# A change to a kernel

A Trainium2 kernel in raw Bass. Each change is traced through the code before it is run; then its result is given, and at the end why.

## The inputs

From the reference program:

~~~python
D_MODEL = 1024
BATCH = 1
SEQ = 256
DEPTH = 1
DEC_BATCH = 8
DEC_SEQ = 1
PAST_LEN = 1024
PAGE_SIZE = 128
POOL_WINDOWS = (2, 4, 8, 16)
POOL_GROUPS = len(POOL_WINDOWS)
POOL_GDIM = D_MODEL // 16
POOL_W = POOL_GROUPS * POOL_GDIM
POOL_BUF = max(POOL_WINDOWS) - 1
HEAD_DIM = 64
ATT_HEADS = D_MODEL // 128
ATT_W = ATT_HEADS * HEAD_DIM
MOBA_BLOCK = 256
MOBA_TOPK = 3
MOBA_QCHUNK = 32
DN_HEADS = D_MODEL // 256
DN_DK = 64
DN_DV = 64
DN_W = DN_HEADS * DN_DV
DN_CHUNK = 64
CONV_W = 4
MIX_W = POOL_W + ATT_W + DN_W
D_FF = -(-8 * D_MODEL // (3 * 256)) * 256
N_MOD = 6
IN_SPLITS = (POOL_W, ATT_W, ATT_W, ATT_W, DN_W, DN_W, DN_W, DN_W, DN_HEADS, DN_HEADS)
IN_COLS = sum(IN_SPLITS)
NORM_EPS = 1e-6
kernel_name = 'hybrid_pool_moba_gdn_decode_step'
~~~

The reference program's inputs, by name, type and shape:

~~~text
x_prompt: float32 [1, 256, 1024]
x_sample: float32 [8, 1, 1024]
cache_k: float32 [1, 80, 128, 8, 64]
cache_v: float32 [1, 80, 128, 8, 64]
state_pool: float32 [1, 8, 15, 256]
state_conv: float32 [1, 8, 3, 768]
state_delta: float32 [1, 8, 4, 64, 64]
page_table: int32 [8, 8]
c_prompt: float32 [1, 1024]
c_sample: float32 [8, 1024]
norm1_w: float32 [1, 1024]
ada_w: float32 [1, 1024, 6144]
ada_b: float32 [1, 6144]
w_in: float32 [1, 1024, 2824]
pool_w: float32 [1, 4, 64, 64]
pool_scale: float32 [1, 256]
q_norm_w: float32 [1, 64]
k_norm_w: float32 [1, 64]
conv_w: float32 [1, 4, 768]
a_log: float32 [1, 4]
dt_bias: float32 [1, 4]
dn_norm_w: float32 [1, 64]
w_out: float32 [1, 1024, 1024]
norm2_w: float32 [1, 1024]
w_gate: float32 [1, 1024, 2816]
w_up: float32 [1, 1024, 2816]
w_down: float32 [1, 2816, 1024]
~~~

## The kernel

This version passes the check below. Parts that the changes do not touch are left out, as marked.

~~~python
from contextlib import ExitStack
import concourse.bass as bass
from concourse import mybir
F32 = mybir.dt.float32
F32R = mybir.dt.float32r
I32 = mybir.dt.int32
ALU = mybir.AluOpType
ACT = mybir.ActivationFunctionType
AX = mybir.AxisListType.X
P = 128
EPS = 1e-6
FAR = 1.0e30
MOBA_BLOCK = 256
TOPK = 3
WINDOWS = (2, 4, 8, 16)
RING = 5
PARTS = 3
SLOT = 2048
def build(nc, x_prompt, x_sample, cache_k, cache_v, state_pool, state_conv, state_delta, page_table,
# ... lines 20 to 23 left out
    _, T, D = x_prompt.shape
    NS = x_sample.shape[0]
    NPHYS, PAGE, H, HD = cache_k.shape[1:]
    NPG = page_table.shape[1]
    POOLW = state_pool.shape[3]
# ... lines 29 to 33 left out
    NT = T + NS
    NC = 1 + NS
    DC = D // P
    TT = T // P
    AW = H * HD
    AC = AW // P
    PCH = POOLW // P
    GC = GH * DV // P
    QC0, KC0, VC0 = PCH, PCH + AC, PCH + 2 * AC
    CV0 = PCH + 3 * AC
    CVN = CW3 // P
    Z0 = CV0 + CVN
    PJ = Z0 + GC
    FC = DFF // P
    NB = NPG * PAGE // MOBA_BLOCK
    PPB = MOBA_BLOCK // PAGE
    SCALE = float(HD) ** -0.5
    assert T == 2 * P and T <= MOBA_BLOCK and PAGE == P and D == DC * P and HD == DK == DV == 64
    assert PJ * P + 2 * GH == w_in.shape[2] and PJ == FC and NS * NPG * H == 512 and AW == 512
    IW = SLOT // DC
    PGI = SLOT // AW
# ... lines 55 to 64 stand in the diff
            stream.append(("win", n))
        elif st == "A":
            stream += [("ada", 2 * n), ("ada", 2 * n + 1)]
        elif st == "K":
# ... lines 69 to 71 left out
    win_order = [n for st, n in ORDER if st == "W"]
    def out_count(j):
        return 2 * win_order.index(j // 2) + j % 2 + 1
    stream += [("wout", i) for i in range(D // IW)]
    for i in range(DFF // IW):
        stream += [("gate", i), ("up", i)]
    DKT = [(a, min(a + DC, FC)) for a in range(0, FC, DC)]
    stream += [("down", (i, j)) for i in range(D // IW) for j in range(len(DKT))]
    split = stream[stream.index(("wout", 0)):]
    place = {it: (n % RING, n // RING) for n, it in enumerate(stream)}
    ctx = ExitStack()
    with ctx:
        sb = lambda name, shape, dt=F32: ctx.enter_context(nc.sbuf_tensor(name, shape, dt))
        mixers = ExitStack()
        tmp = lambda name, shape, dt=F32: mixers.enter_context(nc.sbuf_tensor(name, shape, dt))
        sems = {}
        def sem(name):
            if name not in sems:
                sems[name] = ctx.enter_context(nc.semaphore(name))
            return sems[name]
        ring = sb("ring", [P, RING, SLOT])
        x_nat = sb("x_nat", [P, TT + 1, D])
        xT = sb("xT", [P, DC, NT])
        hT = sb("hT", [P, DC, NT])
        mixT = sb("mixT", [P, DC, NT])
        modT = sb("modT", [P, 6 * DC, NC])
        scA = sb("scA", [P, DC, NC])
        constT = sb("constT", [P, 96])
        rbc = sb("rbc", [P, 4, NT])
        ident = sb("ident", [P, P])
        ones = sb("ones", [P, P])
        nat8 = sb("nat8", [NS, 3, AW])
        vnat = sb("vnat", [P, TT, AW])
        eps = sb("eps", [P, 2])
        table = sb("table", [1, NS * NPG], I32)
        S2 = sb("S2", [P, GC, DV])
        sv = sb("sv", [P, 3, GC, NS])
# ... lines 109 to 115 stand in the diff
        R_Q = R_CW + (NCV + 1) * CVN
        NR = R_Q + 3
        proj = tmp("proj", [P, PJ, NT])
        cv = tmp("cv", [P, CVN, NT])
# ... lines 120 to 126 left out
        sel8 = tmp("sel8", [2 * AC, AC, P])
        selh = sel8[0:GH, 0:GC, :]
        headsum = tmp("headsum", [P, AC, 2 * AC])
        selc = tmp("selc", [P, NS, 32])
        dm8 = tmp("dm8", [P, H])
        vn = tmp("vn", [P, TT, GH * DV])
        rcnt = tmp("rcnt", [P, PCH, T])
        wba = tmp("wba", [P, DC, 2 * GH])
        poolw = tmp("poolw", [P, PCH, 64])
        gcol = tmp("gcol", [GH, 4])
# ... lines 137 to 142 stand in the diff
        w_a, w_b = w_ab[:, 0:512], w_ab[:, 512:1024]
# ... lines 144 to 150 stand in the diff
        smpT = tmp("smpT", [P, 2, 2, 3 * P])
        sm, pT = smpT[:, 0, :, :], smpT[:, 1, :, :]
        st4 = tmp("st4", [P, 2, 8])
        ab = smpT[0:GH, :, :, :].rearrange("p a b c -> p (a b c)")[:, 0:5 * NT].rearrange("p (a t) -> p a t", a=5)
# ... lines 155 to 162 left out
        sq4 = mats[:, 2:4, :, :, :].rearrange("p a n h i -> p (a n h i)")[:, 0:AC * NT].rearrange("p (c t) -> p c t", c=AC)
# ... lines 164 to 174 left out
        pdT = tmp("pdT", [P, PCH, NT])
# ... lines 176 to 179 left out
        a_hi = sb("a_hi", [P, DC, NT], F32R)
        a_lo = sb("a_lo", [P, DC, NT], F32R)
        w_hi = sb("w_hi", [P, PARTS, SLOT], F32R)
# ... lines 183 to 186 left out
        bank = [ctx.enter_context(nc.psum_tensor(f"bank{i}", [P, 512], F32)) for i in range(8)]
# ... lines 188 to 230 left out
        def _(pe):
            def opened(name, b, readers=1):
                if frees[b]:
                    pe.wait_ge(bank_free[b], frees[b])
                fills[b] += 1
                frees[b] += readers
                assert name not in filled, name
                filled[name] = (b, fills[b])
                freed_by[name] = frees[b]
                return bank[b]
            def closed(ins, name):
                ins.then_inc(bank_full[filled[name][0]], 1)
            def mm(out, lhsT, rhs, start=True, stop=True):
                return pe.matmul(out, lhsT, rhs, start=start, stop=stop, skip_group_check=True)
# ... lines 245 to 247 left out
            closed(pe.transpose(b[:, 0:NR], rows[0:NR, :], ident[0:NR, 0:NR]), "rowsT")
            pe.wait_ge(sem("c_silu"), 1)
            b = opened("cT", 3)
            for c in range(DC):
                last = pe.transpose(b[:, c * NC:(c + 1) * NC], c_nat[:, c * P:(c + 1) * P], ident[32:32 + NC, 32:32 + NC])
            closed(last, "cT")
            pe.wait_ge(sem("x_in"), 16 * (TT + 1))
            for c in range(DC):
                b = opened(f"xT{c}", 4 + c % 4)
                for r in range(TT):
                    pe.transpose(b[:, r * P:(r + 1) * P], x_nat[:, r, c * P:(c + 1) * P], ident[:, :])
                closed(pe.transpose(b[:, T:NT], x_nat[0:NS, TT, c * P:(c + 1) * P], ident[0:NS, 0:NS]), f"xT{c}")
            def ada(j):
                b = opened(f"ada{j}", 3)
                for n in range(2):
                    slot = arrived(pe, ("ada", 2 * j + n)).rearrange("p (k n) -> p k n", k=DC)
                    for kk in range(2):
                        for g in range(4):
                            k = 2 * g + kk
                            last = mm(b[32 * g:32 * g + 32, n * IW:(n + 1) * IW], cT[:, k, :], slot[:, k, :],
                                      kk == 0, kk == 1)
                    if n == 0:
                        used_up(last, ("ada", 2 * j), "pe_read")
                closed(last, f"ada{j}")
                read_by(f"ada{j}", ("ada", 2 * j + 1))
            def ada_turn(j):
                pe.wait_ge(sem("ada_rows"), j + 1)
                b = opened(f"adaT{j}", 3)
# ... lines 276 to 294 stand in the diff
                    j = 2 * item + n
                    b = opened(f"proj{j}", n)
                    for k in range(DC):
                        last = mm(b[:, 0:NT], slot[:, k, n * P:(n + 1) * P], hT[:, k, :], k == 0, k == DC - 1)
                    closed(last, f"proj{j}")
                read_by(f"proj{j}", ("win", item))
            def head_sums(name, ready, src, b_):
                pe.wait_ge(sem(ready), 1)
                b = opened(name, b_)
                for c in range(AC):
                    last = mm(b[0:2 * AC, 0:NT], headsum[:, c, :], src(c), c == 0, c == AC - 1)
                closed(last, name)
            def head_spread(name, ready, row, banks):
                pe.wait_ge(sem(ready), 1)
                for c in range(AC):
                    b = opened(f"{name}{c}", banks[c % len(banks)])
                    closed(mm(b[:, 0:NT], sel8[:, c, :], rbc[0:2 * AC, row, :]), f"{name}{c}")
            def to_rows8(name, ready, c0, n=1):
                pe.wait_ge(sem(ready), n)
                b = opened(name, 2)
                for c in range(AC):
                    last = pe.transpose(b[0:NS, c * P:(c + 1) * P], proj[:, c0 + c, T:NT], ident[:, :])
# ... lines 317 to 321 left out
            def kv_rows(name, c0, ready, n):
                pe.wait_ge(sem(ready), n)
                for r in range(TT):
                    b = opened(f"{name}{r}", 2 + r)
                    for c in range(AC):
# ... lines 327 to 359 left out
            def pool_maps():
                pe.wait_ge(sem("pool_diff"), 1)
                pe.wait_ge(sem("poolw_in"), 16 * 2 * PCH)
# ... lines 363 to 571 left out
            def page_values(q):
                if q == 0:
                    pe.wait_ge(sem("p_ready"), 1)
# ... lines 575 to 596 left out
            go = {
                "W": project, "BA": lambda _: decay_inputs(), "CEXT": lambda _: cached_rows(), "A": ada_pair,
                "QSUM": lambda _: head_sums("qss", "q_sq", lambda c: mixT[:, c, :], 2),
                "KSUM": lambda _: head_sums("kss", "k_sq", lambda c: mixT[:, AC + c, :], 2),
                "DSUM": lambda _: head_sums("dss", "d_sq", lambda c: sq4[:, c, :], 4),
                "QNORM": lambda _: head_spread("qn", "q_rec", 0, (2, 3)),
                "KNORM": lambda _: head_spread("kn", "k_rec", 1, (2, 3)),
                "DNORM": lambda _: head_spread("dn", "d_rec", 2, (4, 5, 6, 7)),
                "QR": lambda _: to_rows8("q8", "q_done", QC0), "QB": q_spread,
                "KR": lambda _: to_rows8("k8", "k_done", KC0),
                "VR": lambda _: to_rows8("v8", "proj_out", VC0, out_count(VC0 + AC - 1)),
                "KROW": lambda _: kv_rows("krow", KC0, "k_done", 1),
                "VROW": lambda _: kv_rows("vrow", VC0, "proj_out", out_count(VC0 + AC - 1)),
                "GN": lambda _: dn_heads(), "GC": lambda _: dn_cumulate(), "GBC": lambda _: dn_spread(),
                "ROWS": lambda _: dn_rows(), "KK": lambda _: dn_products(), "TI": lambda _: dn_first(),
                "L": dn_inner, "M": dn_outer, "TAILS": lambda _: tails(), "POOL": lambda _: pool_maps(),
                "S": lambda _: att_start(), "H": att_head, "HE": lambda _: att_out(H - 1),
                "UA": lambda _: dn_values(), "UB": lambda _: state("state1", 0, 5, "vn", 1),
                "UC": lambda _: dn_carry(), "UD": lambda _: dn_out(), "XA": lambda _: step_old(),
                "XB": lambda _: step_spread(), "XC": lambda _: step_new(), "XD": lambda _: out_sums(),
                "OWN": lambda _: own_scores(), "DMAX": lambda _: spread_max(), "DEXP": lambda _: denominators(),
                "V": page_values, "VE": lambda _: page_end(),
            }
            for st, n in ORDER:
                if st in go:
                    go[st](n)
            def parts(item):
                n = split.index(item)
                pe.wait_ge(sem("w_split"), n + 1)
                return [w[:, n % PARTS, :].rearrange("p (k n) -> p k n", n=IW) for w in (w_hi, w_lo)]
            def mm3(out, w, k, cols, acts, ka, start, stop):
                mm(out, w[0][:, k, cols], acts[0][:, ka, :], start, False)
                mm(out, w[0][:, k, cols], acts[1][:, ka, :], False, False)
                return mm(out, w[1][:, k, cols], acts[0][:, ka, :], False, stop)
            def parts_read(item, name):
# ... lines 632 to 637 stand in the diff
                    j = 2 * i + n
                    b = opened(f"out{j}", 2 * (i % 2) + n)
                    for k in range(DC):
# ... lines 641 to 648 stand in the diff
                    for n in range(2):
# ... lines 650 to 655 stand in the diff
            pe.wait_ge(sem("hidden"), FC)
            for i in range(D // IW):
                for n in range(2):
                    opened(f"down{2 * i + n}", 4 * (i % 2) + n)
                for m, (k0, k1) in enumerate(DKT):
                    w = parts(("down", (i, m)))
                    for n in range(2):
                        for k in range(k0, k1):
                            last = mm3(bank[4 * (i % 2) + n][:, 0:NT], w, k - k0, slice(n * P, (n + 1) * P),
# ... lines 665 to 674 left out
            for r in range(TT + 1):
                m = P if r < TT else NS
                for hlf in range(2):
                    b = opened(f"y{r}{hlf}", 2 + 4 * (r % 2) + hlf)
                    for c in range(4):
                        last = pe.transpose(b[0:m, c * P:(c + 1) * P], xT[:, 4 * hlf + c, r * P:r * P + m], ident[:, :])
                    closed(last, f"y{r}{hlf}")
        @block.vector
        def _(v):
            step = order(v, "dve_step")
            def tt(out, a, b_, op):
                return v.tensor_tensor(out, a, b_, op)
            def bc(ap, shape):
                return ap.to_broadcast(shape)
            def inc(ins, name):
                ins.then_inc(sem(name), 1)
            step(v.memset(cT[:, :, :], 0.0))
            v.memset(eps[:, 0:1], EPS)
            step(v.memset(eps[:, 1:2], 1.0))
# ... lines 694 to 698 left out
            freed(v.tensor_copy(cT[:, :, 0:NC], b[:, 0:DC * NC].rearrange("p (c r) -> p c r", c=DC)), "cT")
            v.wait_ge(bank_free[3], frees_at("cT"))
            v.sem_inc(sem("cT_made"), 1)
# ... lines 702 to 714 stand in the diff
                dst = modT[:, 4 * j:4 * j + 4, :]
                freed(v.tensor_reduce(dst, seen, AX, ALU.add), f"adaT{j}")
                v.wait_ge(bank_free[filled[f"adaT{j}"][0]], frees_at(f"adaT{j}"))
                step(tt(dst, dst, bc(constT[:, 4 * j:4 * j + 4].unsqueeze(2), [P, 4, NC]), ALU.add))
            def modulation(sc, wrow):
# ... lines 720 to 744 stand in the diff
            def head_norm(name, c0, row, done):
                for c in range(AC):
                    b = full(v, f"{name}{c}")
                    last = v.scalar_tensor_tensor(out=proj[:, c0 + c, :], in0=proj[:, c0 + c, :],
# ... lines 749 to 752 left out
                v.sem_inc(sem(done), 1)
            def rows8(name, n, done):
# ... lines 755 to 757 left out
                v.sem_inc(sem(done), 1)
            def k_item(q, hf):
                slot = arrived(v, ("k", (q, hf)))
                v.wait_ge(sem("qb"), q + 1)
                ins = tt(prod[:, :].rearrange("p (k n) -> p k n", k=PGI), slot.rearrange("p (k n) -> p k n", k=PGI),
                         bc(qb[:, q % 2:q % 2 + 1, :], [P, PGI, AW]), ALU.mult)
                used_up(ins, ("k", (q, hf)), "keys_read")
                v.wait_ge(*released[("k", (q, hf))])
                o = (q * NPG + hf * PGI) * H
                ins = v.tensor_reduce(s_all[:, o:o + PGI * H], prod[:, :].rearrange("p (g d) -> p g d", d=HD), AX, ALU.add)
# ... lines 768 to 774 left out
            def att_mask(h):
                b = full(v, f"S{h}")
                freed(tt(sm[:, h % 2, :], b[:, 0:3 * P], cmask[:, :, :].rearrange("p a k -> p (a k)"), ALU.add), f"S{h}")
                v.wait_ge(bank_free[filled[f"S{h}"][0]], frees_at(f"S{h}"))
# ... lines 779 to 835 left out
            def pool_maps(_):
                v.wait_ge(sem("proj_out"), out_count(PCH - 1))
# ... lines 838 to 985 left out
            def step_old(_):
# ... lines 987 to 990 left out
                step(tt(sv[:, 1, :, :], cv[:, 2 * GC:3 * GC, T:NT], sv[:, 0, :, :], ALU.subtract))
                step(tt(sv[:, 0, :, :], sv[:, 1, :, :], bgs[:, 0, :, :], ALU.mult))
                vd = P1[:, :, :, :].rearrange("p n h i -> p (n h i)").rearrange("p (q c w) -> p q c w", q=NS, c=GC)
                for c in range(GC):
                    last = tt(vd[:, :, c, :], bc(i64[:, :].unsqueeze(1), [P, NS, DV]),
                              bc(sv[:, 0, c, :].unsqueeze(2), [P, NS, DV]), ALU.mult)
                inc(last, "vdiag")
                for c in range(GC):
                    tt(Ss[:, :, c, :], Ss[:, :, c, :], bc(bgs[:, 1, c, :].unsqueeze(2), [P, NS, DV]), ALU.mult)
            def step_spread(_):
                for n in range(2):
                    b = full(v, f"vbc{n}")
                    hq = NS // 2
                    for c in range(GC):
                        last = tt(Sx[:, n * hq:(n + 1) * hq, c, :],
                                  b[:, :].rearrange("p (q c w) -> p q c w", q=hq, c=GC)[:, :, c, :],
                                  bc(cv[:, GC + c, T + n * hq:T + (n + 1) * hq].unsqueeze(2), [P, hq, DV]), ALU.mult)
                    freed(last, f"vbc{n}")
                v.wait_ge(bank_free[7], frees_at("vbc1"))
                inc(tt(x_nat[:, 0, :], x_nat[:, 0, :], x_nat[:, 1, :], ALU.add), "Snew")
            def step_new(_):
                b = full(v, "qS")
                freed(v.tensor_copy(pdT[:, :, T:NT], b[:, 0:GC * NS].rearrange("p (c q) -> p c q", c=GC)), "qS")
                v.wait_ge(bank_free[4], frees_at("qS"))
                v.sem_inc(sem("o_done"), 1)
            def out_norm(_):
                v.wait_ge(sem("rooto"), 2)
                step(v.reciprocal(rbc[:, 0:GC, :], rbc[:, 0:GC, :]))
                step(v.scalar_tensor_tensor(out=pdT[:, :, :].rearrange("p c t -> p (c t)"),
                                            in0=pdT[:, :, :].rearrange("p c t -> p (c t)"),
# ... lines 1021 to 1027 stand in the diff
                inc(tt(own8[:, 1, :].rearrange("p (q h) -> p q h", h=H), bc(ident[0:NS, 0:NS].unsqueeze(2), [NS, NS, H]),
                       bc(own8[:, 0, 0:H].unsqueeze(1), [NS, NS, H]), ALU.mult), "own_diag")
                b = full(v, "own")
                freed(v.tensor_copy(sm64[:, 2, :, :].rearrange("p q h -> p (q h)"), b[:, 0:NS * H]), "own")
                b = full(v, "gsum")
# ... lines 1033 to 1043 stand in the diff
                freed(v.tensor_reduce(tokmax[:, :], b[:, :].rearrange("p (n t) -> p n t", n=4), AX, ALU.max), "sT")
                v.wait_ge(bank_free[4], frees_at("sT"))
                v.wait_ge(sem("tails_out"), 64)
                for n in range(4):
                    last = v.tensor_scalar(w_a[:, n * P:(n + 1) * P], ident[:, :], tokmax[:, n:n + 1], None, ALU.mult)
                inc(last, "max_diag")
            def spread_max(_):
                b = full(v, "pmax")
                freed(tt(paged(w_b), paged(b[:, :]), bc(c4.unsqueeze(2), [P, NS * NB, PPB, H]), ALU.add), "pmax")
                v.wait_ge(bank_free[5], frees_at("pmax"))
                step(v.tensor_reduce(sm64[:, 0, :, :], queried(w_b).rearrange("p q n h -> p q h n"), AX, ALU.max))
                step(tt(sm64[:, 1, :, :], sm64[:, 0, :, :], sm64[:, 2, :, :], ALU.max))
                tt(sm64[:, 3, :, :], sm64[:, 2, :, :], sm64[:, 1, :, :], ALU.subtract)
# ... lines 1057 to 1063 stand in the diff
                b = full(v, "den")
                freed(v.tensor_reduce(sm64[:, 4, :, :], queried(b[:, :]).rearrange("p q n h -> p q h n"), AX, ALU.add), "den")
                v.wait_ge(bank_free[6], frees_at("den"))
                step(tt(sm64[:, 4, :, :], sm64[:, 4, :, :], sm64[:, 3, :, :], ALU.add))
                step(v.reciprocal(sm64[:, 4, :, :], sm64[:, 4, :, :]))
                tt(sm64[:, 5, :, :], sm64[:, 3, :, :], sm64[:, 4, :, :], ALU.mult)
                inc(tt(pP.rearrange("p (q n) m -> p q n m", q=NS)[:, :, :, 0:H], queried(w_b),
                       bc(sm64[:, 4, :, :].unsqueeze(2), [P, NS, NPG, H]), ALU.mult), "p_ready")
            def page_values(q):
# ... lines 1073 to 1077 left out
                freed(tt(stg[:, q % 2, :].rearrange("p (h d) -> p h d", d=HD), b[:, :].rearrange("p (h d) -> p h d", d=HD),
                         bc(dm8[:, :].unsqueeze(2), [P, H, HD]), ALU.mult), f"pv{q}")
                v.wait_ge(bank_free[4 + q % 2], frees_at(f"pv{q}"))
                v.sem_inc(sem("pv_masked"), 1)
            def mix_low(_):
                v.wait_ge(sem("mix_hi"), 1)
                inc(tt(a_lo[:, :, 0:T], mixT[:, :, 0:T], a_hi[:, :, 0:T], ALU.subtract), "mix_lo")
            def page_end(_):
# ... lines 1086 to 1090 left out
                for c in range(AC):
                    last = v.tensor_reduce(mixT[:, PCH + c, T:NT],
                                           b[:, c * P:(c + 1) * P].rearrange("p (g r) -> p r g", g=4)[:, 0:NS, :], AX, ALU.add)
# ... lines 1094 to 1102 left out
            go = {
# ... lines 1104 to 1113 left out
                "A": mod_reduce, "V": page_values, "VE": page_end,
                "MX": mix_low,
            }
            for st, n in ORDER:
                if st in go:
                    go[st](n)
            def residual(name, j, gate, done):
                b = full(v, name)
                m = gate * DC + j
                v.scalar_tensor_tensor(out=xT[:, j, 0:T], in0=b[:, 0:T], scalar=modT[:, m, 0:1], in1=xT[:, j, 0:T],
                                       op0=ALU.mult, op1=ALU.add)
                freed(tt(sv[:, 0, 0, :], b[:, T:NT], modT[:, m, 1:NC], ALU.mult), name)
                v.wait_ge(bank_free[filled[name][0]], frees_at(name))
                inc(tt(xT[:, j, T:NT], xT[:, j, T:NT], sv[:, 0, 0, :], ALU.add), done)
                v.wait_ge(sem(done), j + 1)
            def w_low(n):
                item = split[n]
                c = width(item)
                v.wait_ge(sem("w_high"), n + 1)
                if n >= PARTS:
                    v.wait_ge(*part_free[split[n - PARTS]])
                used_up(tt(w_lo[:, n % PARTS, 0:c], arrived(v, item)[:, 0:c], w_hi[:, n % PARTS, 0:c], ALU.subtract),
                        item, "w_split")
            v.wait_ge(sem("mix_hi"), 2)
            inc(tt(a_lo[:, :, T:NT], mixT[:, :, T:NT], a_hi[:, :, T:NT], ALU.subtract), "mix_lo")
            done = 0
            for n in range(PARTS):
                w_low(n)
            at = PARTS
            for j in range(DC):
                residual(f"out{j}", j, 2, "x1")
                if j % 2 and at < D // IW + 2:
# ... lines 1146 to 1154 stand in the diff
                own = hidden[:, f % 2, :]
                freed(tt(own, rbc[:, f % 4, :], b[:, 0:NT], ALU.mult), f"up{f}")
                v.wait_ge(bank_free[filled[f"up{f}"][0]], frees_at(f"up{f}"))
                step(v.tensor_copy(hid_hi[:, f, :], own))
                inc(tt(hid_lo[:, f, :], own, hid_hi[:, f, :], ALU.subtract), "hidden")
            n0 = D // IW
            for n in range(at, len(split) + 2):
                if n < len(split):
                    w_low(n)
                kind, i = split[n - 2]
                if kind == "up":
                    for f in (2 * i, 2 * i + 1):
                        hide(f)
                if kind == "down" and i[1] == len(DKT) - 1:
# ... lines 1169 to 1179 left out
        def _(a):
            step = order(a, "act_step")
            def inc(ins, name):
                ins.then_inc(sem(name), 1)
# ... lines 1184 to 1189 left out
            for g in range(2 * PCH):
# ... lines 1191 to 1195 left out
            for c in range(1, DC, 2):
                b = full(a, f"xT{c}")
                freed(a.activation(xT[:, c, :], b[:, 0:NT], ACT.Copy), f"xT{c}")
# ... lines 1199 to 1202 left out
            inc(a.activation(hT[:, :, :], xT[:, :, :], ACT.Square), "sq1")
            def ada_rows(j):
                b = full(a, f"ada{j}")
                if j:
                    full(a, f"adaT{j - 1}")
# ... lines 1208 to 1216 stand in the diff
                    b = full(a, nm)
# ... lines 1218 to 1224 stand in the diff
                    b = full(a, f"proj{j}")
                    freed(a.activation(proj[:, j, :], b[:, 0:NT], ACT.Copy), f"proj{j}")
                    a.wait_ge(bank_free[n], frees_at(f"proj{j}"))
                    a.sem_inc(sem("proj_out"), 1)
            def q_copy(q):
# ... lines 1230 to 1232 left out
                freed(a.activation(qb[:, q % 2, :], b[:, :], ACT.Copy), f"qb{q}")
                a.wait_ge(bank_free[2], frees_at(f"qb{q}"))
                a.sem_inc(sem("qb"), 1)
            def take(name, dst, rows_, cols, done):
                b = full(a, name)
                freed(a.activation(dst, b[0:rows_, 0:cols], ACT.Copy), name)
                a.wait_ge(bank_free[filled[name][0]], frees_at(name))
                a.sem_inc(sem(done), 1)
# ... lines 1241 to 1246 left out
            def att_pT(h):
# ... lines 1248 to 1255 left out
                freed(a.activation(pT[:, h % 2, :], b[:, 0:3 * P], ACT.Copy), f"PT{h}")
# ... lines 1257 to 1264 left out
            def head_root(name, row, scale, done):
# ... lines 1266 to 1269 left out
                a.sem_inc(sem(done), 1)
# ... lines 1271 to 1281 left out
            def conv_gates(_):
                a.wait_ge(sem("conv_done"), 1)
                a.activation(proj[:, Z0:Z0 + GC, :], proj[:, Z0:Z0 + GC, :], ACT.Silu).then_inc(sem("z_silu"), 1)
# ... lines 1285 to 1306 left out
            def dn_first(_):
                for n in range(TT):
                    b = full(a, f"T0{n}")
                    freed(a.activation(Tn[:, n, :, :], b[:, :].rearrange("p (h i) -> p h i", h=GH), ACT.Copy), f"T0{n}")
                    a.wait_ge(bank_free[4 + n], frees_at(f"T0{n}"))
                    a.sem_inc(sem("Tn"), 1)
            def dn_inner(s):
                for n in range(TT):
                    b = full(a, f"P1{s}{n}")
                    freed(a.activation(P1[:, n, :, :], b[:, :].rearrange("p (h i) -> p h i", h=GH), ACT.Copy), f"P1{s}{n}")
                    a.wait_ge(bank_free[4 + n], frees_at(f"P1{s}{n}"))
                    a.sem_inc(sem("P1"), 1)
            def dn_values(_):
                b = full(a, "kc")
                freed(a.activation(kcT[:, :, :], b[:, 0:GC * P].rearrange("p (c i) -> p c i", c=GC), ACT.Copy), "kc")
                a.wait_ge(bank_free[4], frees_at("kc"))
                a.sem_inc(sem("kcT"), 1)
            def out_squares(_):
                a.wait_ge(sem("o_done"), 1)
                inc(a.activation(sq4[:, 0:GC, :], pdT[:, :, :], ACT.Square), "o_sq")
            def out_roots(_):
                a.wait_ge(sem("k_done"), 1)
                for c in range(GC):
                    b = full(a, f"oss{c}")
                    freed(a.activation(rbc[:, c, :], b[:, 0:NT], ACT.Sqrt, bias=eps[:, 0:1], scale=1.0 / DV), f"oss{c}")
                    a.wait_ge(bank_free[6 + c], frees_at(f"oss{c}"))
                    a.sem_inc(sem("rooto"), 1)
            def page_exps(_):
                a.wait_ge(sem("shifted"), 1)
# ... lines 1336 to 1342 stand in the diff
                    att_exp(h + 1)
                att_pT(h)
            go = {
                "W": project, "QSUM": lambda _: head_root("qss", 0, 1.0 / HD, "rootq"),
                "KSUM": lambda _: head_root("kss", 1, 1.0 / HD, "rootk"), "DSUM": lambda _: head_root("dss", 2, 1.0, "rootd"),
                "QB": q_copy, "KROW": k_rows, "VROW": v_rows, "TAILS": tails, "CONV": conv_gates, "AB": decays,
                "GC": chunk_decays, "GBC": decay_matrices, "TI": dn_first, "L": dn_inner, "UA": dn_values,
                "XC": out_squares, "XD": out_roots, "S": lambda _: att_exp(0), "H": att_head, "A": ada_rows,
                "DMAX": page_exps, "MX": mix_high,
            }
            for st, n in ORDER:
                if st in go:
                    go[st](n)
            def w_high(n):
                item = split[n]
                c = width(item)
                if n >= PARTS:
                    a.wait_ge(*part_free[split[n - PARTS]])
# ... lines 1361 to 1373 stand in the diff
                kind, i = split[n - 2]
                if kind == "gate":
                    for f in (2 * i, 2 * i + 1):
# ... lines 1377 to 1379 left out
                        freed(a.activation(rbc[:, f % 4, :], b[:, 0:NT], ACT.Silu), f"gate{f}")
# ... lines 1381 to 1383 left out
        def _(g):
            step = order(g, "pool_step")
            def zeros(ap):
                step(g.memset(ap, 0.0))
            def diagonal(ap, base, pattern):
                return g.affine_select(out=ap, in_=ap, compare_op=ALU.not_equal, fill=1.0, base=base, pattern=pattern,
# ... lines 1390 to 1397 stand in the diff
            step(g.memset(i64[:, :], 0.0))
            step(g.memset(sel8[:, :, :], 0.0))
            step(g.memset(headsum[:, :, :], 0.0))
# ... lines 1401 to 1406 left out
            for q in range(4):
                step(diagonal(dm8[:, :], -32 * q, [[-1, H]]))
# ... lines 1409 to 1411 left out
            step(g.affine_select(out=sel8[:, :, :].rearrange("p c (w d) -> p c w d", w=2),
                                 in_=sel8[:, :, :].rearrange("p c (w d) -> p c w d", w=2), compare_op=ALU.not_equal,
                                 fill=1.0, base=0, pattern=[[-2, AC], [-1, 2], [0, HD]], channel_multiplier=1))
            for c in range(AC):
                for h2 in range(2):
                    step(g.memset(headsum[64 * h2:64 * h2 + 64, c, 2 * c + h2:2 * c + h2 + 1], 1.0))
            step(g.affine_select(out=triu[:, :], in_=triu[:, :], compare_op=ALU.is_ge, fill=0.0, base=0,
                                 pattern=[[1, P]], channel_multiplier=-1))
            for n in (0, 2):
                step(g.affine_select(out=cmask[:, n, :], in_=cmask[:, n, :], compare_op=ALU.is_ge, fill=-FAR, base=0,
                                     pattern=[[-1, P]], channel_multiplier=1))
            for s in range(7):
# ... lines 1424 to 1426 left out
                step(g.affine_select(out=part, in_=part, compare_op=ALU.is_ge, fill=0.0, base=0,
# ... lines 1428 to 1430 left out
            g.sem_inc(sem("masks_made"), 1)
# ... lines 1432 to 1435 left out
            g.sem_inc(sem("iota_made"), 1)
# ... lines 1437 to 1461 left out
            g.wait_ge(sem("proj_out"), out_count(PCH - 1))
            g.wait_ge(sem("rcnt_made"), 1)
            g.wait_ge(sem("cT_made"), 1)
# ... lines 1465 to 1467 left out
            for c in range(PCH):
                src, at = proj[:, c, 0:T], 0
# ... lines 1470 to 1505 left out
        def _(sp):
            sp.dma_start(c_nat[0:1, :], c_prompt).then_inc(sem("c_in"), 16)
            sp.dma_start(c_nat[1:NC, :], c_sample).then_inc(sem("c_in"), 16)
            for r, src, m in ((R_ADAB, ada_b, 6 * DC), (R_N1, norm1_w, DC), (R_N2, norm2_w, DC), (R_PS, pool_scale, PCH)):
                sp.dma_start(rows[r:r + m, :], src.rearrange("o (m p) -> (o m) p", p=P)).then_inc(sem("rows_in"), 16)
            sp.dma_start(rows[R_CW:R_Q, :], conv_w[0].rearrange("i (c p) -> (i c) p", p=P)).then_inc(sem("rows_in"), 16)
            for n, src in enumerate((q_norm_w, k_norm_w, dn_norm_w)):
                for w in range(2):
                    sp.dma_start(rows[R_Q + n:R_Q + n + 1, 64 * w:64 * w + 64], src).then_inc(sem("rows_in"), 16)
            sp.dma_start(table[:, :], page_table.rearrange("q n -> (q n)").unsqueeze(0)).then_inc(sem("table_in"), 16)
            cols = {"ada": ada_w, "win": w_in, "wout": w_out, "gate": w_gate, "up": w_up}
            held = [None] * RING
            loaded = False
# ... lines 1519 to 1524 stand in the diff
                dst = ring[:, s, :]
                if kind in cols:
                    sp.dma_start(dst.rearrange("p (k n) -> p k n", k=DC),
                                 cols[kind][0].rearrange("(k p) n -> p k n", p=P)[:, :, i * IW:(i + 1) * IW])\
                      .then_inc(slot_full[s], 16)
                elif kind == "down":
                    k0, k1 = DKT[i[1]]
                    sp.dma_start(dst[:, 0:(k1 - k0) * IW].rearrange("p (k n) -> p k n", n=IW),
# ... lines 1533 to 1545 stand in the diff
                if it == ("win", 6):
                    sp.wait_ge(sem("sq1"), 1)
                    for c in range(GC):
                        for w in range(2):
                            sp.dma_start(Ss[64 * w:64 * w + 64, :, c, :],
# ... lines 1551 to 1554 left out
def kernel(**inputs):
# ... lines 1556 to 1560 left out
    sp, sc, sd = (inputs[n].shape for n in ("state_pool", "state_conv", "state_delta"))
    outs = [xp, xs, (1, xp[0], xp[1], *ck[3:]), (1, xp[0], xp[1], *ck[3:]), (1, xs[0], xs[1], *ck[3:]),
            (1, xs[0], xs[1], *ck[3:]), (1, xp[0], *sp[2:]), sp, (1, xp[0], *sc[2:]), sc, (1, xp[0], *sd[2:]), sd]
    nc = _bacc.Bacc("TRN2", target_bir_lowering=False, num_devices=1)
    arrays, args = {}, []
    for name in _INS:
        a = _np.ascontiguousarray(inputs[name])
        arrays[f"in_{name}_dram"] = a
        args.append(nc.dram_tensor(f"in_{name}_dram", a.shape, _mybir.dt.from_np(a.dtype), kind="ExternalInput").ap())
    for i, shape in enumerate(outs):
        args.append(nc.dram_tensor(f"out_{i}_dram", shape, _mybir.dt.float32, kind="ExternalOutput").ap())
# ... lines 1572 to 1574 left out
~~~

## The check

Each version is built for the chip and then run in the instruction-level simulator with its race detector on. The run must end, and the outputs must be finite and agree with the reference within bounds. A version can fail by a data race, a semaphore race, a deadlock, NaN or inf, wrong values, a read of memory that it has not written, or a refusal by the build. The simulator fills memory that was never written with NaN and refuses most reads of bytes that still belong to an earlier tile.

## Change 1, to the kernel above

~~~diff
--- before.py
+++ after.py
@@ -55,10 +55,10 @@
     HALVES = NPG // PGI
     stream = [("ada", i) for i in range(2 * D // IW)]
     NA = 6 * D // IW // 2
-    ORDER = ("W1 W2 QSUM W7 QNORM QR W8 QB0 QB1 W9 CEXT K0 W10 CONV BA K1 AB DSUM W3 K2 DNORM W4 KSUM GN K3 GC W5 "
-             "KNORM GBC KR QB2 K4 ROWS KK W6 K5 TI VR QB3 L1 KROW W0 K6 M1 VROW L2 K7 M2 QB4 TAILS L3 S K8 M3 H0 K9 "
-             "L4 QB5 M4 H1 A4 H2 L5 K10 M5 A5 QB6 POOL H3 K11 H4 L6 M6 K12 UA H5 UB A6 H6 UC K13 QB7 UD H7 A7 HE XA "
-             "K14 XB A8 XC XD K15 A9 OWN A10 DMAX A11 DEXP V0 V1 V2 MX V3 V4 V5 V6 V7 VE").split()
+    ORDER = ("W1 W2 QSUM W7 QNORM QR W8 QB0 QB1 W9 CEXT K0 W10 CONV BA W3 AB DSUM K1 W4 DNORM KSUM K2 GN W5 K3 GC "
+             "KNORM GBC KR QB2 K4 ROWS KK W6 K5 TI VR QB3 L1 KROW W0 K6 M1 VROW L2 K7 M2 QB4 TAILS L3 S K8 M3 A4 H0 K9 "
+             "L4 QB5 M4 H1 A5 H2 L5 K10 M5 A6 QB6 H3 K11 H4 L6 K12 M6 POOL H5 UA A7 K13 H6 QB7 UB K14 UC H7 UD A8 K15 HE "
+             "OWN XA DMAX XB A9 DEXP XC A10 XD V0 A11 V1 V2 MX V3 V4 V5 V6 V7 VE").split()
     ORDER = [(st.rstrip("0123456789"), int("0" + st.lstrip("ABCDEFGHIJKLMNOPQRSTUVWXYZ"))) for st in ORDER]
     for st, n in ORDER:
         if st == "W":
@@ -109,7 +109,6 @@
         mats = tmp("mats", [P, 4, TT, GH, P])
         BTP1 = tmp("BTP1", [P, 2, TT, GH, P])
         c_nat = x_nat[32:32 + NC, TT, :]
-        rows = tmp("rows", [P, P])
         R_ADAB, R_N1, R_N2 = 0, 6 * DC, 7 * DC
         R_PS = 8 * DC
         R_CW = R_PS + PCH
@@ -137,6 +136,8 @@
         stg = tmp("stg", [P, 2, AW])
         qb = tmp("qb", [P, 2, AW])
         prod = tmp("prod", [P, SLOT])
+        rows = prod[:, 1024:1024 + P]
+        cmp4 = prod[:, 1024:1024 + NS * NB * H].rearrange("p (q n h) -> p q n h", q=NS, n=NB)
         s_all = tmp("s_all", [P, 512])
         pP = prod[:, :].rearrange("p (a m) -> p a m", m=32)
         w_ab = tmp("w_ab", [P, 1024])
@@ -144,7 +145,6 @@
         gate4 = tmp("gate4", [P, NS, NB, H])
         cnt4 = tmp("cnt4", [P, NS, NB, H])
         g4, c4 = (m[:, :, :, :].rearrange("p q k h -> p (q k) h") for m in (gate4, cnt4))
-        cmp1 = tmp("cmp1", [P, NS, H])
         sm64 = tmp("sm64", [P, 6, NS, H])
         own8 = tmp("own8", [NS, 2, 64])
         tokmax = tmp("tokmax", [P, 4])
@@ -276,19 +276,20 @@
                 for n in range(4):
                     last = pe.transpose(b[:, n * P:(n + 1) * P], adaS[:, n * P:(n + 1) * P], ident[:, :])
                 closed(last, f"adaT{j}")
-            pe.wait_ge(sem("cT_made"), 1)
-            pe.wait_ge(sem("masks_made"), 1)
-            for j in range(2 * D // IW // 2):
-                ada(j)
-                ada_turn(j)
             def square_sums(name, ready, src):
                 pe.wait_ge(sem(ready), 1)
                 b = opened(name, 0)
                 for c in range(DC):
                     last = mm(b[:, 0:NT], ones[:, :], src[:, c, :], c == 0, c == DC - 1)
                 closed(last, name)
-            square_sums("ss1", "sq1", hT)
-            pe.wait_ge(sem("h1"), 1)
+            pe.wait_ge(sem("cT_made"), 1)
+            for j in range(2 * D // IW // 2):
+                ada(j)
+                ada_turn(j)
+                if j == 1:
+                    square_sums("ss1", "sq1", hT)
+            pe.wait_ge(sem("masks_made"), 1)
+            pe.wait_ge(sem("h1"), DC)
             def project(item):
                 slot = arrived(pe, ("win", item)).rearrange("p (k n) -> p k n", k=DC)
                 for n in range(2):
@@ -632,6 +633,11 @@
                 b, n = filled[name]
                 part_free[item] = (bank_full[b], n)
             pe.wait_ge(sem("mix_lo"), 2)
+            def square_sum(c):
+                pe.wait_ge(sem("sq2"), c + 1)
+                if c == 0:
+                    opened("ss2", 4)
+                return mm(bank[4][:, 0:NT], ones[:, :], hT[:, c, :], c == 0, c == DC - 1)
             for i in range(D // IW):
                 w = parts(("wout", i))
                 for n in range(2):
@@ -641,8 +647,11 @@
                         last = mm3(b[:, 0:NT], w, k, slice(n * P, (n + 1) * P), (a_hi, a_lo), k, k == 0, k == DC - 1)
                     closed(last, f"out{j}")
                 parts_read(("wout", i), f"out{j}")
-            square_sums("ss2", "sq2", hT)
-            pe.wait_ge(sem("h2_lo"), 1)
+                if i:
+                    square_sum(2 * i - 2)
+                    square_sum(2 * i - 1)
+            square_sum(DC - 2)
+            closed(square_sum(DC - 1), "ss2")
             for i in range(DFF // IW):
                 for m, kind in enumerate(("gate", "up")):
                     w = parts((kind, i))
@@ -650,6 +659,8 @@
                         name = f"{kind}{2 * i + n}"
                         b = opened(name, 4 * (i % 2) + 2 * m + n)
                         for k in range(DC):
+                            if i + m + n == 0:
+                                pe.wait_ge(sem("h2_lo"), k + 1)
                             last = mm3(b[:, 0:NT], w, k, slice(n * P, (n + 1) * P), (a_hi, a_lo), k, k == 0, k == DC - 1)
                         closed(last, name)
                     parts_read((kind, i), name)
@@ -702,13 +713,6 @@
             for c in range(0, DC, 2):
                 b = full(v, f"xT{c}")
                 freed(v.tensor_copy(xT[:, c, :], b[:, 0:NT]), f"xT{c}")
-            v.wait_ge(sem("iota_made"), 1)
-            for c in range(PCH):
-                for g in range(2):
-                    r = slice(64 * g, 64 * g + 64)
-                    v.tensor_scalar(rcnt[r, c, :], rcnt[r, c, :], float(WINDOWS[2 * c + g]), None, ALU.min)
-            step(v.tensor_scalar(eps[:, 0:1], eps[:, 0:1], 1.0, None, ALU.mult))
-            v.reciprocal(rcnt[:, :, :], rcnt[:, :, :]).then_inc(sem("rcnt_made"), 1)
             def mod_reduce(j):
                 b = full(v, f"adaT{j}")
                 seen = b[:, :].rearrange("p (t g r) -> p t r g", t=4, g=4)[:, :, 0:NC, :]
@@ -720,25 +724,31 @@
                 step(v.scalar_tensor_tensor(out=scA[:, :, :], in0=modT[:, sc * DC:(sc + 1) * DC, :], scalar=1.0,
                                             in1=bc(constT[:, wrow:wrow + DC].unsqueeze(2), [P, DC, NC]),
                                             op0=ALU.add, op1=ALU.mult))
-            def norm_apply(root, sh, done):
-                v.wait_ge(sem(root), 1)
-                step(v.reciprocal(rbc[:, 0, :], rbc[:, 0, :]))
-                step(tt(hT[:, :, :], xT[:, :, :], bc(rbc[:, 0:1, :], [P, DC, NT]), ALU.mult))
-                for c in range(DC):
-                    v.tensor_scalar(hT[:, c, 0:T], hT[:, c, 0:T], scA[:, c, 0:1],
-                                    modT[:, sh * DC + c, 0:1], ALU.mult, ALU.add)
+            def norm_rows(sh):
                 step(tt(hT[:, :, T:NT], hT[:, :, T:NT], scA[:, :, 1:NC], ALU.mult))
-                inc(tt(hT[:, :, T:NT], hT[:, :, T:NT], modT[:, sh * DC:(sh + 1) * DC, 1:NC], ALU.add), done)
+                step(tt(hT[:, :, T:NT], hT[:, :, T:NT], modT[:, sh * DC:(sh + 1) * DC, 1:NC], ALU.add))
+            for j in range(2 * DC // 4):
+                mod_reduce(j)
+                if j == 1:
+                    v.wait_ge(sem("root1"), 1)
+                    step(v.reciprocal(rbc[:, 0, :], rbc[:, 0, :]))
+                    step(tt(hT[:, :, :], xT[:, :, :], bc(rbc[:, 0:1, :], [P, DC, NT]), ALU.mult))
+            modulation(1, R_N1)
+            norm_rows(0)
+            for c in range(DC):
+                inc(v.tensor_scalar(hT[:, c, 0:T], hT[:, c, 0:T], scA[:, c, 0:1], modT[:, c, 0:1], ALU.mult, ALU.add), "h1")
+            v.wait_ge(sem("iota_made"), 1)
+            for c in range(PCH):
+                for g in range(2):
+                    r = slice(64 * g, 64 * g + 64)
+                    step(v.tensor_scalar(rcnt[r, c, :], rcnt[r, c, :], float(WINDOWS[2 * c + g]), None, ALU.min))
+            v.reciprocal(rcnt[:, :, :], rcnt[:, :, :]).then_inc(sem("rcnt_made"), 1)
             v.wait_ge(sem("pbuf_in"), 16)
             for g, w in enumerate(WINDOWS):
                 last = v.tensor_reduce(pd8[:, 0, 64 * g:64 * g + 64],
                                        pbuf.rearrange("b (t c) -> b c t", t=NBUF)[:, 64 * g:64 * g + 64, NBUF - w + 1:NBUF],
                                        AX, ALU.add)
             inc(last, "pool_rows")
-            for j in range(2 * DC // 4):
-                mod_reduce(j)
-            modulation(1, R_N1)
-            norm_apply("root1", 0, "h1")
             def head_rec(root, row, done):
                 v.wait_ge(sem(root), 1)
                 inc(v.reciprocal(rbc[0:2 * AC, row, :], rbc[0:2 * AC, row, :]), done)
@@ -1021,7 +1031,7 @@
                                             scalar=constT[:, R_Q + 2:R_Q + 3],
                                             in1=rbc[:, 0:GC, :].rearrange("p c t -> p (c t)"), op0=ALU.mult, op1=ALU.mult))
                 v.wait_ge(sem("z_silu"), 1)
-                step(tt(mixT[:, PCH + AC:DC, :], pdT[:, :, :], proj[:, Z0:Z0 + GC, :], ALU.mult))
+                inc(tt(mixT[:, PCH + AC:DC, :], pdT[:, :, :], proj[:, Z0:Z0 + GC, :], ALU.mult), "delta_mixed")
             def own_scores(_):
                 step(tt(prod[0:NS, 0:AW], nat8[:, 0, :], nat8[:, 1, :], ALU.mult))
                 step(v.tensor_reduce(own8[:, 0, 0:H], prod[0:NS, 0:AW].rearrange("p (h d) -> p h d", d=HD), AX, ALU.add))
@@ -1033,11 +1043,13 @@
                 freed(v.tensor_reduce(g4, b[:, :].rearrange("p (n t h) -> p n h t", t=PPB, h=H), AX, ALU.add), "gsum")
                 v.wait_ge(bank_free[7], frees_at("gsum"))
                 step(v.memset(cnt4[:, :, :, :], 0.0))
-                for n in range(NB):
-                    for m in range(NB):
-                        if m != n:
-                            step(tt(cmp1[:, :, :], gate4[:, :, m, :], gate4[:, :, n, :], ALU.is_ge if m < n else ALU.is_gt))
-                            step(tt(cnt4[:, :, n, :], cnt4[:, :, n, :], cmp1[:, :, :], ALU.add))
+                for m in range(NB):
+                    for n0, n1, op in ((0, m + 1, ALU.is_gt), (m + 1, NB, ALU.is_ge)):
+                        if n0 < n1:
+                            last = tt(cmp4[:, :, n0:n1, :], bc(gate4[:, :, m:m + 1, :], [P, NS, n1 - n0, H]),
+                                      gate4[:, :, n0:n1, :], op)
+                    step(last)
+                    step(tt(cnt4[:, :, :, :], cnt4[:, :, :, :], cmp4[:, :, :, :], ALU.add))
                 step(v.tensor_scalar(g4, c4, float(min(TOPK, NB + 1)), None, ALU.is_lt))
                 step(v.tensor_scalar(c4, g4, FAR, -FAR, ALU.mult, ALU.add))
                 b = full(v, "sT")
@@ -1057,7 +1069,6 @@
                 step(tt(queried(w_b), queried(s_all[:, :]), bc(sm64[:, 1, :, :].unsqueeze(2), [P, NS, NPG, H]), ALU.subtract))
                 inc(v.tensor_scalar(w_b, w_b, 0.0, None, ALU.min), "shifted")
             def denominators(_):
-                v.wait_ge(sem("rooto"), 2)
                 step(v.memset(prod[:, :], 0.0))
                 v.wait_ge(sem("exp8"), 1)
                 inc(tt(paged(w_b), paged(w_b), bc(g4.unsqueeze(2), [P, NS * NB, PPB, H]), ALU.mult), "exps")
@@ -1146,9 +1157,20 @@
                     w_low(at)
                     at += 1
             modulation(4, R_N2)
-            norm_apply("root2", 3, "h2")
-            v.wait_ge(sem("h2_hi"), 1)
-            inc(tt(a_lo[:, :, :], hT[:, :, :], a_hi[:, :, :], ALU.subtract), "h2_lo")
+            v.wait_ge(sem("root2"), 1)
+            step(v.reciprocal(rbc[:, 0, :], rbc[:, 0, :]))
+            step(tt(hT[:, :, T:NT], xT[:, :, T:NT], bc(rbc[:, 0:1, T:NT], [P, DC, NS]), ALU.mult))
+            norm_rows(3)
+            def h2_low(c):
+                v.wait_ge(sem("h2_hi"), c + 1)
+                inc(tt(a_lo[:, c, :], hT[:, c, :], a_hi[:, c, :], ALU.subtract), "h2_lo")
+            for c in range(DC):
+                step(tt(hT[:, c, 0:T], xT[:, c, 0:T], rbc[:, 0, 0:T], ALU.mult))
+                inc(v.tensor_scalar(hT[:, c, 0:T], hT[:, c, 0:T], scA[:, c, 0:1], modT[:, 3 * DC + c, 0:1],
+                                    ALU.mult, ALU.add), "h2")
+                if c:
+                    h2_low(c - 1)
+            h2_low(DC - 1)
             def hide(f):
                 v.wait_ge(sem("silu"), f + 1)
                 b = full(v, f"up{f}")
@@ -1208,9 +1230,6 @@
                 freed(a.activation(adaS[:, :], b[:, :], ACT.Copy), f"ada{j}")
                 a.wait_ge(bank_free[3], frees_at(f"ada{j}"))
                 a.sem_inc(sem("ada_rows"), 1)
-            for j in range(2 * D // IW // 2):
-                ada_rows(j)
-            a.wait_ge(sem("cT_made"), 1)
             def roots(name, banks, scale, done):
                 for c in range(banks):
                     nm = f"{name}{c}" if banks > 1 else name
@@ -1218,7 +1237,11 @@
                     freed(a.activation(rbc[:, c, :], b[:, 0:NT], ACT.Sqrt, bias=eps[:, 0:1], scale=scale), nm)
                     a.wait_ge(bank_free[filled[nm][0]], frees_at(nm))
                     a.sem_inc(sem(done), 1)
-            roots("ss1", 1, 1.0 / D, "root1")
+            a.wait_ge(sem("cT_made"), 1)
+            for j in range(2 * D // IW // 2):
+                ada_rows(j)
+                if j == 1:
+                    roots("ss1", 1, 1.0 / D, "root1")
             def proj_out(item):
                 for n in range(2):
                     j = 2 * item + n
@@ -1336,7 +1359,7 @@
                 a.activation(sm64[:, 3, :, :], sm64[:, 3, :, :], ACT.Exp, scale=SCALE)
                 inc(a.activation(w_b, w_b, ACT.Exp, scale=SCALE), "exp8")
             def mix_high(_):
-                a.wait_ge(sem("p_ready"), 1)
+                a.wait_ge(sem("delta_mixed"), 1)
                 inc(a.activation(a_hi[:, :, 0:T], mixT[:, :, 0:T], ACT.Copy), "mix_hi")
             def att_head(h):
                 if h + 1 < H:
@@ -1361,13 +1384,17 @@
                 inc(a.activation(w_hi[:, n % PARTS, 0:c], arrived(a, item)[:, 0:c], ACT.Copy), "w_high")
             a.wait_ge(sem("mix"), 1)
             inc(a.activation(a_hi[:, :, T:NT], mixT[:, :, T:NT], ACT.Copy), "mix_hi")
-            for n in range(D // IW + 2):
+            for n in range(PARTS + 1):
                 w_high(n)
-            a.wait_ge(sem("x1"), DC)
-            inc(a.activation(hT[:, :, :], xT[:, :, :], ACT.Square), "sq2")
+            for j in range(DC):
+                if j in (2, 4):
+                    w_high(PARTS + j // 2)
+                a.wait_ge(sem("x1"), j + 1)
+                inc(a.activation(hT[:, j, :], xT[:, j, :], ACT.Square), "sq2")
             roots("ss2", 1, 1.0 / D, "root2")
-            a.wait_ge(sem("h2"), 1)
-            inc(a.activation(a_hi[:, :, :], hT[:, :, :], ACT.Copy), "h2_hi")
+            for c in range(DC):
+                a.wait_ge(sem("h2"), c + 1)
+                inc(a.activation(a_hi[:, c, :], hT[:, c, :], ACT.Copy), "h2_hi")
             for n in range(D // IW + 2, len(split) + 2):
                 if n < len(split):
                     w_high(n)
@@ -1390,8 +1417,8 @@
                                        channel_multiplier=1)
             zeros(ident[:, :])
             step(diagonal(ident[:, :], 0, [[-1, P]]))
+            step(g.memset(ones[:, :], 1.0))
             g.sem_inc(sem("ident_made"), 1)
-            step(g.memset(ones[:, :], 1.0))
             step(g.memset(blk[:, :], 0.0))
             step(g.memset(selc[:, :, :], 0.0))
             step(g.memset(dm8[:, :], 0.0))
@@ -1519,6 +1546,13 @@
             for it in stream:
                 kind, i = it
                 s = place[it][0]
+                if kind in "kv":
+                    if not loaded:
+                        sp.wait_ge(sem("table_in"), 16)
+                        loaded = True
+                    first = i[0] * NPG + i[1] * PGI
+                    pages = [sp.value_load(table[0:1, first + k:first + k + 1], min_val=0, max_val=NPHYS - 1)
+                             for k in range(PGI)]
                 if held[s] is not None:
                     sp.wait_ge(*released[held[s]])
                 held[s] = it
@@ -1533,13 +1567,8 @@
                                  w_down[0, k0 * P:k1 * P].rearrange("(k p) n -> p k n", p=P)[:, :, i[0] * IW:(i[0] + 1) * IW])\
                       .then_inc(slot_full[s], 16)
                 else:
-                    if not loaded:
-                        sp.wait_ge(sem("table_in"), 16)
-                        loaded = True
                     cache = cache_k if kind == "k" else cache_v
-                    for k in range(PGI):
-                        at = i[0] * NPG + i[1] * PGI + k
-                        page = sp.value_load(table[0:1, at:at + 1], min_val=0, max_val=NPHYS - 1)
+                    for k, page in enumerate(pages):
                         sp.dma_start(dst[:, k * AW:(k + 1) * AW],
                                      cache[0, bass.ds(page, 1)].rearrange("o t h d -> (o t) (h d)"))\
                           .then_inc(slot_full[s], 16)
~~~

### Trace

1. Hunks in order.
- `ORDER`: `OWN`, `DMAX`, `DEXP` move ahead of `XC`, `XD`; `W3`–`W5`, `A4`–`A11`, `POOL`, `K`, `U` items shift.
- `rows` becomes `prod[:, 1024:1152]`; new `cmp4` at `prod[:, 1024:1280]`; `cmp1` goes.
- PE: `ss1` (bank 0) moves after `adaT1`; `masks_made` waited later; `h1` waited to 8.
- PE: `ss2` moves to bank 4, per chunk on `sq2`; `h2_lo` waited per `k`.
- DVE: `rcnt` and `pd8` blocks move after norm 1; `norm_apply` is split; `delta_mixed` added; ranking loop rewritten; `rooto` wait removed from `denominators`; norm 2 per chunk.
- ACT: `root1` after `ada_rows(1)`; `mix_high` waits on `delta_mixed`; `w_high`, `sq2`, `h2_hi` per chunk.
- Pool: `ones` memset before `ident_made`.
- SP: `value_load` hoisted above the slot wait.

2. Constants: DC=8, IW=256, NT=264, PGI=4, NB=4, H=8, PARTS=3, PCH=2, CVN=6. `NR`: R_PS=64, R_CW=66, and conv rows 4·6=24 give R_Q=90, NR=93, within 128 rows.

3. `rows` inside `prod`. SP's DMAs write it, and the PE reads it in `rowsT`. The next writer is `k_item` on DVE, `tt(prod[:, :]...)`, after `v.wait_ge(sem("qb"), q + 1)`. `qb` follows projection, which follows `h1`, which needs `adaT` banks filled later than `rowsT` on the PE. The tensor engine page of the Trainium skill states that matmuls complete in program order, and a transpose is a matmul. The overwrite comes after the read.

4. Early ada loop, j=0..3. PE: `ada1`, `adaT1`, then `ss1` waits `sq1`, raised by ACT before its loop. ACT: `ada_rows(1)`, `roots("ss1")`, `ada_rows(2)`. PE `ada(2)` opens bank 3 after DVE frees `adaT1` in `mod_reduce(1)`, which precedes DVE's `root1` wait. No cycle forms. `ones` is now complete before `ident_made`; the PE's wait on it lies in left-out lines 245–247. `hT` as squares is read by `ss1` before `root1`, so the DVE overwrite is ordered. Does DVE see the odd `xT` chunks written by ACT? `root1` follows `sq1`, which the ACT Square raises after reading them. `ada` no longer waits `masks_made`, and its printed operands are `cT`, `slot`, `adaS`, `ident`, none of them a mask.

5. `h1` is incremented 8 times, and PE waits for 8. Each `tensor_scalar` writes `0:T`, and `norm_rows` stepped its `T:NT` writes before. Formerly `masks_made` and `h1` held the PE; both remain.

6. The moved `pd8` reduction reads `pbuf` and signals `pool_rows` later than before. The definitions of `pbuf` and `pd8` are left out.

7. Ranking loop. m=0: ranges (0,1) `is_gt`, (1,4) `is_ge`. m=2: (0,3), (3,4). m=3: (0,4) only. For n=m, `is_gt` against itself gives 0; for n>m `is_ge`, for n<m `is_gt`, as before. All 256 columns are written each trip. The two compares write disjoint ranges and `step(last)` covers the later one; the same pattern of signalling on the last of several DVE ops orders the add, since the DVE queue is strict FIFO. The next trip's write follows the stepped add. `prod[0:NS, 0:AW]` uses columns 0..511, disjoint from 1024..1279. `K15` precedes `OWN`, and `own_scores` writes `prod` after the reduce of `k_item` as it did before; line 768 onward is left out.

8. The removed `v.wait_ge(sem("rooto"), 2)`. With `DEXP` before `XD`, PE order is `den`, `XC`, `XD`; keeping the wait would hang DVE before `step_new`. What did it guard? `denominators` begins with `step(v.memset(prod[:, :], 0.0))`. The DVE's earlier unsignalled work matters: `step_old` ends with bare `tt(Ss...)`, `spread_max` has a bare `tt(sm64[:, 3]...)` followed by a stepped op. `XB` now stands between `DMAX` and `DEXP`, ending in `inc(..., "Snew")` on `x_nat`. The memset's hazards are earlier readers of `prod`, all on DVE and stepped (step 7). `sq4` aliases `mats`, not `prod`. `w_b` is guarded by `exp8`. No printed line makes `prod` depend on `rooto`.

9. PSUM banks in the new tail. `opened` counts fills per bank, so only ordering cycles matter. PE: `own`, `gsum` (7), `sT` (4), `XA`, `pmax` (5), `vbc0/1` (7 for the second), `adaT9` (3), `den` (6), `qS` (4), `oss` (6, 7), `pv` (4, 5). PE, DVE and ACT walk the same `ORDER`, so each bank listed here is freed by its consumer in the stage that fills it. `max_diag` waits on `tails_out`, and `TAILS` stands well before. `Sx`, `Ss`, `vd` (alias of `P1`) keep their order XA, XB, XC. `step_spread` writes `x_nat[:, 0, :]`, unrelated to `w_a`, `w_b`.

10. `mix_high`. Before, `p_ready` followed `out_norm` on DVE. Now `DEXP` precedes `XD`, so `delta_mixed`, raised by the write of `mixT[:, PCH + AC:DC, :]`, takes over. Is the loss of `step` harmful? `mix_low` reads `mixT` after `mix_hi`, which follows `delta_mixed`. The ACT read of `T:NT` follows on the same ACT queue after that wait. The DVE's next stage `V0` writes `stg`; `residual` later writes `sv`, and `out_roots` keeps `rbc` ordered through `rooto`. Pool and attention columns of `mixT` come from `POOL` and `HE`, earlier than `XD`.

11. `wout` with `ss2`. Banks for `out`: i=0: 0,1; i=1: 2,3; i=2: 0,1; i=3: 2,3; bank 4 holds only `ss2`. DVE: `w_low(0..2)`, then `w_low(3)` after j=1, `w_low(4)` after j=3, `w_low(5)` after j=5. ACT: `w_high(0..3)`, with 3 waiting on wout0 (`out1`). At j=2 `w_high(4)` waits wout1, which needs `w_split` 2, already given. At j=4 `w_high(5)` waits wout2 (`w_split` 3). PE after i=1 needs `sq2` 1, 2, from `x1` 1, 2. `residual(2)` needs `out2`, filled. PE after i=2 needs `sq2` 3, 4: ACT passes `w_high(4)`, `x1` 3, 4 come. i=3 needs `w_split` 4, given after j=1. `sq2` 5..8 follow `w_high(5)`; `w_low(5)` finds `w_high` 6. No deadlock. ACT's Square overwrites `hT[:, j]`, last read by PE `project`, long complete before `x1`.

12. Norm 2. `root2` follows `ss2`, closed after all `out` matmuls, so `a_hi`, `a_lo` and `hT` are free. c=0: stepped multiply, `h2`=1, ACT copies chunk 0, `h2_hi`=1; c=1 then `h2_low(0)`. Last: `h2_low(7)` waits 8. PE waits `h2_lo` k+1 in `gate0`; later groups inherit 8. Each semaphore has one incrementing engine. `rbc[:, 0]` is overwritten by Silu of `gate0`, whose close follows `h2_lo`=8, after the last multiply.

13. SP holds four `pages` values at once, each used before the next item's loads; `table_in` is waited first. `kind in "kv"` is true only for "k" and "v" among the kinds.

14. Weighing. No printed line yields a race, cycle or wrong value; SBUF use shrinks. The riskiest accesses are the memset of `prod` without `rooto`, closed by the stepped adds of `cmp4`, and the read of `mixT`, closed by `a.wait_ge(sem("delta_mixed"), 1)`. Aliases in left-out lines under the new `ORDER` leave a data race as the residual risk. The forecast is a pass.

Verdict before the run: it passes the check (chance of passing: 62 in 100).

### Result

The version passed the check.

## Why change 1 passed

A near version failed with a data race:

~~~text
RaceCondition: Single-core race (core 0)
WRITE(mixT) without proper synchronization with prior op READ(mixT) which is Activation instruction #131, but this WRITE is only synchronized with Activation instructions through #129.
Prior Instruction I-5048 : ACT Activation wait:S[p_ready]>=1 out=[dt.float32r@a_hi_set:[[2112, 128], [264, 8], [1, 256]]] in=[dt.float32@mixT_set:[[2112, 128], [264, 8], [1, 256]], 0, 1, 0] func=ActivationFunctionType.Copy  update:S[mix_hi]++1
[cut]
~~~

From that version to this one:

~~~diff
--- before.py
+++ after.py
@@ -1032,5 +1032,5 @@
                                             in1=rbc[:, 0:GC, :].rearrange("p c t -> p (c t)"), op0=ALU.mult, op1=ALU.mult))
                 v.wait_ge(sem("z_silu"), 1)
-                step(tt(mixT[:, PCH + AC:DC, :], pdT[:, :, :], proj[:, Z0:Z0 + GC, :], ALU.mult))
+                inc(tt(mixT[:, PCH + AC:DC, :], pdT[:, :, :], proj[:, Z0:Z0 + GC, :], ALU.mult), "delta_mixed")
             def own_scores(_):
                 step(tt(prod[0:NS, 0:AW], nat8[:, 0, :], nat8[:, 1, :], ALU.mult))
@@ -1360,5 +1360,5 @@
                 inc(a.activation(w_b, w_b, ACT.Exp, scale=SCALE), "exp8")
             def mix_high(_):
-                a.wait_ge(sem("p_ready"), 1)
+                a.wait_ge(sem("delta_mixed"), 1)
                 inc(a.activation(a_hi[:, :, 0:T], mixT[:, :, 0:T], ACT.Copy), "mix_hi")
             def att_head(h):
~~~

The change most easily breaks at `mix_high`. It copies `mixT[:, :, 0:T]` on ScalarE, all 8 chunks of 256 columns, as the message's `[[2112, 128], [264, 8], [1, 256]]` shows. `out_norm` writes chunks 6 and 7 on VectorE: `mixT[:, PCH + AC:DC, :]`.

The rule comes from the Trainium skill, "Trainium Architecture — The Big Picture": engines run in parallel and are ordered only by semaphores. The wait before the copy must therefore be raised by the last writer, or after that write has completed.

In the old `ORDER`, `XD` came before `DEXP`, so `p_ready` was raised after that write. The new `ORDER` has `DEXP XC A10 XD`, so `p_ready` is raised before it. The near version kept `a.wait_ge(sem("p_ready"), 1)`. Its message names the reader, I-5048, with `wait:S[p_ready]>=1` and `update:S[mix_hi]++1`. The writer is cut from the message; the diff points to the multiply in `out_norm`, the only write of `mixT` that it changes. That write is synchronized with Activation only through #129, and the read is #131. On a chip `a_hi` could take stale values for those chunks (not run).

This version puts `"delta_mixed"` on the write itself, and `a.wait_ge(sem("delta_mixed"), 1)` holds the copy until the write completes. The simulator pass settles nothing about the chip.

The trace in hindsight. Step 10 decided it: it saw that `DEXP` now precedes `XD` and that `delta_mixed` replaces `p_ready`, the lines the near version lacks.

Step 8 is false in "earlier readers of `prod`, all on DVE and stepped": `rows` is now `prod[:, 1024:1024 + P]`, which the PE reads in `rowsT`; step 3 had already ordered that read. Step 10 is too wide in saying that the attention columns of `mixT` come from stages earlier than `XD`: `page_end` writes `mixT[:, PCH + c, T:NT]` in `VE`, after `XD`, though `mix_high` reads only `0:T`.

Resting on left-out lines: step 4 (the PE's wait for `ones`), step 6 (`pbuf`, `pd8`), steps 7 and 8 (the end of `k_item`), step 9 (the PE stages that fill the banks of the tail), step 10 (DVE's mapping of `XD` to `out_norm`), step 11 (the last reader of `hT`). The run settles these, the removed `rooto` wait and the unseen aliases for the simulator only.

To carry over. When a stage list that several engines walk is reordered, check each cross-engine wait whose semaphore is not raised by the writer of the data: the stage that raises it must still come after that writer. Here `p_ready` covered the `mixT` write only while `XD` preceded `DEXP`.
